# A change to a kernel

A Trainium2 kernel in Tile for eight cores. Each change is traced through the code before it is run; then its result is given, and at the end why.

## The inputs

From the reference program:

~~~python
D_MODEL = 1024
BATCH = 1
SEQ = 1024
DEPTH = 2
N_MIXERS = 2
N_A = (DEPTH + 1) // 2
N_B = DEPTH // 2
N_META = 16
EXPAND = 2
E_CONV = EXPAND * D_MODEL
CONV_WIDTH = 3
E_MLSTM = EXPAND * D_MODEL
N_HEADS = 4
DV = E_MLSTM // N_HEADS
DK = DV // 2
QK = N_HEADS * DK
CHUNK = 64
RMS_EPS = 1e-6
kernel_name = "hybrid_shortconv_mlstm_interleaved"
_drawn_inputs = setup_float32
def setup_float32(seed: int = 0) -> dict:
    key = jax.random.key(0)
    ks = jax.random.split(key, 12)
    f32 = jnp.float32
    x = jax.random.normal(ks[0], (BATCH, SEQ, D_MODEL), f32)
    meta_tokens = jax.random.normal(ks[1], (N_META, D_MODEL), f32)
    norm_w = 1.0 + 0.05 * jax.random.normal(ks[2], (DEPTH, D_MODEL), f32)
    conv_in_w = jax.random.normal(ks[3], (N_A, D_MODEL, 4 * E_CONV), f32) * D_MODEL ** -0.5
    conv_w = jax.random.normal(ks[4], (N_A, CONV_WIDTH, E_CONV), f32) * CONV_WIDTH ** -0.5
    conv_out_w = jax.random.normal(ks[5], (N_A, E_CONV, D_MODEL), f32) * E_CONV ** -0.5
    n_in = 2 * QK + 3 * E_MLSTM + 2 * N_HEADS
    mlstm_in_w = jax.random.normal(ks[6], (N_B, D_MODEL, n_in), f32) * D_MODEL ** -0.5
    i_bias = 0.1 * jax.random.normal(ks[7], (N_B, N_HEADS), f32)
    f_bias = jnp.linspace(3.0, 6.0, N_HEADS, dtype=f32)[None, :] + 0.1 * jax.random.normal(ks[8], (N_B, N_HEADS), f32)
    mlstm_gate_b = jnp.concatenate([i_bias, f_bias], axis=-1)
    mlstm_head_norm_w = 1.0 + 0.05 * jax.random.normal(ks[9], (N_B, E_MLSTM), f32)
    mlstm_out_w = jax.random.normal(ks[10], (N_B, E_MLSTM, D_MODEL), f32) * E_MLSTM ** -0.5
    final_norm_w = 1.0 + 0.05 * jax.random.normal(ks[11], (D_MODEL,), f32)
    return {"x": x, "meta_tokens": meta_tokens, "norm_w": norm_w, "conv_in_w": conv_in_w,
            "conv_w": conv_w, "conv_out_w": conv_out_w, "mlstm_in_w": mlstm_in_w,
            "mlstm_gate_b": mlstm_gate_b, "mlstm_head_norm_w": mlstm_head_norm_w,
            "mlstm_out_w": mlstm_out_w, "final_norm_w": final_norm_w}
def setup_float32(seed=0):
    import zlib
    import numpy as np
    out = dict(_drawn_inputs(seed))
    spreads = {}
    factors = {'mlstm_head_norm_w': 4.128}
    for name, (base, spread) in spreads.items():
        noise = np.random.default_rng([zlib.crc32(name.encode()), seed]).standard_normal(out[name].shape)
        drawn = base * np.exp(spread * noise) if base else spread * noise
        out[name] = __import__('jax').numpy.asarray(drawn.astype(out[name].dtype))
    for name, factor in factors.items():
        out[name] = (out[name] * factor).astype(out[name].dtype)
    return out
def setup_inputs():
    return {k: jnp.asarray(v).astype(jnp.bfloat16) for k, v in setup_float32(0).items()}
~~~

## The kernel

This version passes the check below.

~~~python
from concourse import mybir
import concourse.bass as bass
from concourse.libnrt import PhysicalAddress, TRN2_NUM_CORES_PER_NODE, get_dma_mask_from_physical
from concourse.kernels.custom_comms.subchip_allgather import plan
BF = mybir.dt.bfloat16
F32 = mybir.dt.float32
AF = mybir.ActivationFunctionType
OP = mybir.AluOpType
ENG = mybir.EngineType
GROUPS = [list(range(8))]
EPS = 1e-6
BIG = 1e30
CH1 = [(0, 400, ((16, 0, 0, 384),)), (400, 320, ((0, 3, 0, 256), (256, 5, 0, 64))), (720, 320, ((0, 5, 64, 64), (64, 6, 0, 256)))]
NP = 80
TBLK = [(0, 1), (3, 2), (4, 5), (7, 6)]
def input_shard_spec():
    return {}
def kernel(tc, ins, outs):
    nc = tc.nc
    with (
        tc.manual_schedule(engines={ENG.PE, ENG.SP, ENG.DVE, ENG.Activation}),
        tc.sbuf_pool(name="c", bufs=1) as cp,
        tc.psum_pool(name="ps", bufs=8) as pp,
    ):
        _body(tc, nc, ins, outs[0], cp, pp)
def _body(tc, nc, ins, out, cp, pp):
    x, meta = ins["x"], ins["meta_tokens"]
    v_, s_, g_, t_ = nc.vector, nc.scalar, nc.gpsimd, nc.tensor
    l1_cm = tc.sbuf_pool(name="l1", bufs=1)
    l1 = l1_cm.__enter__()
    w_cm = tc.sbuf_pool(name="w1", bufs=2)
    wp = w_cm.__enter__()
    def ps(name="ps", dtype=F32, n=512, tag="ps"):
        return pp.tile([128, n], dtype, tag=tag, name=name, bufs=6 if tag == "ps" else 2)
    xs = l1.tile([128, 3, 1024], BF, name="xs")
    xw = l1.tile([NP, 1024], BF, name="xw")
    ms = l1.tile([128, 128], BF, name="ms")
    rowsA = l1.tile([16, 128], BF, name="rowsA")
    rowsB = l1.tile([10, 128], BF, name="rowsB")
    mo = l1.tile([2, 1024], BF, name="mo")
    xr = x[0].rearrange("(i p) d -> p i d", p=128)
    nc.sync.dma_start(out=xs[:, 0, :], in_=xr[:, 0, :])
    nc.sync.dma_start(out=ms[:], in_=meta.rearrange("t (c f) -> (t c) f", f=128))
    nc.sync.dma_start(out=xs[:, 1, :], in_=xr[:, 1, :])
    nc.sync.dma_start(out=xs[:, 2, :], in_=xr[:, 2, :])
    nc.sync.dma_start(out=rowsA[:], in_=ins["norm_w"].rearrange("l (k p) -> (l k) p", p=128))
    pid = nc.sync.partition_id()
    par = nc.sync.snap(pid % 2)
    head = nc.sync.snap(pid // 2)
    W1 = l1.tile([128, 8, 4, 256], BF, name="W1")
    ciw = ins["conv_in_w"][0].rearrange("(k p) c -> p k c", p=128)
    def ldw1(g):
        nc.sync.dma_start(out=W1[:, :, g, :], in_=ciw[:, :, bass.ds(g * 2048 + pid * 256, 256)])
    nc.sync.dma_start(out=xw[:], in_=x[0, bass.ds(pid * NP + 384, NP), :])
    nc.sync.dma_start(out=mo[:], in_=meta[bass.ds(pid * 2, 2), :])
    ldw1(1)
    ldw1(2)
    nc.sync.dma_start(
        out=rowsB[0:6, :],
        in_=ins["conv_w"][0, :, bass.ds(pid * 256, 256)].rearrange("j (m p) -> j m p", p=128),
    )
    ldw1(3)
    ldw1(0)
    for hf in range(2):
        nc.sync.dma_start(
            out=rowsB[6 + 2 * hf:8 + 2 * hf, :],
            in_=ins["mlstm_head_norm_w"][0, bass.ds(head * 512 + (par * 256 if hf == 0 else 256 - par * 256), 256)].rearrange("(m p) -> m p", p=128),
        )
    wo1 = l1.tile([128, 16, 1024], BF, name="wo1")
    cow = ins["conv_out_w"][0].rearrange("(k p) d -> p k d", p=128)
    xo = l1.tile([128, 1024], BF, name="xo")
    W2 = cp.tile([128, 8, 1666], BF, name="W2")
    gb = cp.tile([128, 2], BF, name="gb")
    wo2 = cp.tile([128, 4, 1024], BF, name="wo2")
    wfo = cp.tile([128, 128], BF, name="wfo")
    OV, OG, OK, OQ, OO, OZ = 0, 256, 258, 386, 642, 1154
    def late_loads():
        for q in range(4):
            nc.sync.dma_start(out=wo1[:, 4 * q:4 * q + 4, :], in_=cow[:, 4 * q:4 * q + 4, :])
        nc.sync.dma_start(out=xo[:], in_=x[0, bass.ds(pid * 128, 128), :])
        miw = ins["mlstm_in_w"][0].rearrange("(k p) c -> p k c", p=128)
        def ld2(off, n, src):
            nc.sync.dma_start(out=W2[:, :, off:off + n], in_=miw[:, :, bass.ds(src, n)])
        ld2(OK, 128, head * 256 + par * 128 + 1024)
        ld2(OV, 256, head * 512 + par * 256 + 2048)
        ld2(OG, 1, head + 8192)
        ld2(OG + 1, 1, head + 8196)
        ld2(OQ, 128, head * 256 + par * 128)
        ld2(OQ + 128, 128, head * 256 - par * 128 + 128)
        for o, b in ((OO, 4096), (OZ, 6144)):
            ld2(o, 256, head * 512 + par * 256 + b)
            ld2(o + 256, 256, head * 512 - par * 256 + (b + 256))
    def later_loads():
        gbw = ins["mlstm_gate_b"]
        nc.sync.dma_start(out=gb[:, 0:1], in_=gbw[0:1, bass.ds(head, 1)].partition_broadcast(128))
        nc.sync.dma_start(out=gb[:, 1:2], in_=gbw[0:1, bass.ds(head + 4, 1)].partition_broadcast(128))
        mow = ins["mlstm_out_w"][0]
        nc.sync.dma_start(out=wo2[:, 0:2, :], in_=mow[bass.ds(head * 512 + par * 256, 256), :].rearrange("(k p) d -> p k d", p=128))
        nc.sync.dma_start(out=wo2[:, 2:4, :], in_=mow[bass.ds(head * 512 - par * 256 + 256, 256), :].rearrange("(k p) d -> p k d", p=128))
        nc.sync.dma_start(out=wfo[:], in_=ins["final_norm_w"].rearrange("(o d) -> o d", o=1)[:, bass.ds(pid * 128, 128)].partition_broadcast(128))
    onesb = cp.tile([128, 512], BF, name="onesb")
    mhalf = cp.tile([128, 4], F32, name="mhalf")
    ss = cp.tile([128, 20], F32, name="ss")
    rst = cp.tile([128, 9], F32, name="rst")
    B8 = cp.tile([128, 128], F32, name="B8")
    tiny = cp.tile([128, 1], F32, name="tiny")
    idf = cp.tile([128, 128], F32, name="idf")
    idb = cp.tile([128, 128], BF, name="idb")
    cols = cp.tile([128, 40], F32, name="cols")
    nw0, nw1 = cols[:, 0:8], cols[:, 8:16]
    cw = lambda j, m: cols[:, 16 + 2 * j + m:17 + 2 * j + m]
    hw = lambda ch: cols[:, 22 + ch:23 + ch]
    moT = cp.tile([128, 16], F32, name="moT")
    uT = l1.tile([128, 8, 400], BF, name="uT")
    up = l1.tile([128, 8, NP], BF, name="up")
    uR = l1.tile([128, 8, 8, NP], BF, name="uR")
    onesf = cp.tile([128, 128], F32, name="onesf")
    pc = l1.tile([128, 2, 1042], F32, name="pc")
    def sumsq(src, c, mid, w=1024, n=128):
        scr = wp.tile([128, 1024], BF, tag="scr", name="scr")
        if mid > 0:
            v_.scalar_tensor_tensor(out=scr[0:n, 0:mid], in0=src[:, 0:mid], scalar=1.0 / 1024, in1=src[:, 0:mid], op0=OP.mult, op1=OP.mult, accum_out=ss[0:n, c:c + 1])
        if mid < w:
            scr = wp.tile([128, 1024], BF, tag="scr2", name="scr2", bufs=1)
            s_.activation(out=scr[0:n, mid:w], in_=src[:, mid:w], func=AF.Square, scale=1.0 / 32, accum_out=ss[0:n, 10 + c:11 + c])
    def comb(c):
        v_.scalar_tensor_tensor(out=rst[:, c:c + 1], in0=ss[:, c:c + 1], scalar=EPS, in1=ss[:, 10 + c:11 + c], op0=OP.add, op1=OP.add)
    def pw(lo, hi):
        g_.tensor_tensor(out=rst[:, lo:hi], in0=rst[:, lo:hi], in1=mhalf[:, 0:hi - lo], op=OP.pow)
    def scale(src, c, n=128):
        v_.tensor_scalar(out=src, in0=src, scalar1=rst[0:n, c:c + 1], scalar2=None, op0=OP.mult)
    def evac(pt_, w, ks, eng):
        for j, k in enumerate(ks):
            dst = uT[:, k, 16:16 + w]
            if eng == 0:
                s_.activation(out=dst, in_=pt_[:, w * j:w * j + w], func=AF.Copy, scale=nw0[:, k:k + 1])
            else:
                v_.tensor_scalar(out=dst, in0=pt_[:, w * j:w * j + w], scalar1=nw0[:, k:k + 1], scalar2=None, op0=OP.mult)
    v_.memset(onesb[:], 1.0)
    v_.memset(mhalf[:], -0.5)
    v_.memset(ss[:], 0.0)
    v_.memset(onesf[:], 1.0)
    v_.memset(pc[:, :, 0:2], 0.0)
    vpid = nc.vector.partition_id()
    vpar = nc.vector.snap(vpid % 2)
    gpid = nc.gpsimd.partition_id()
    gpar = nc.gpsimd.snap(gpid % 2)
    s_.activation(out=tiny[:], in_=mhalf[:, 0:1], func=AF.Silu)
    wps = ps("warm", tag="tp")
    warm = lambda n: [t_.matmul(wps[:], lhsT=onesb[:, 0:128], rhs=onesb[:], start=True, stop=True, skip_group_check=True) for _ in range(n)]
    warm(12)
    g_.memset(idf[:], 0.0)
    g_.affine_select(out=idf[:], in_=idf[:], compare_op=OP.not_equal, fill=1.0, base=0,
                     pattern=[[-1, 128]], channel_multiplier=1)
    g_.memset(B8[:], 1.0)
    b8v = B8[:].rearrange("p (a b) -> p a b", b=8)
    g_.affine_select(out=b8v, in_=b8v, compare_op=OP.is_ge, fill=0.0, base=0, pattern=[[-8, 16], [0, 8]], channel_multiplier=1)
    g_.affine_select(out=b8v, in_=b8v, compare_op=OP.is_ge, fill=0.0, base=7, pattern=[[8, 16], [0, 8]], channel_multiplier=-1)
    v_.tensor_copy(out=idb[:], in_=idf[:])
    sumsq(xs[:, 0, :], 0, 512)
    sumsq(ms[:], 2, 128, 128)
    comb(0)
    pw(0, 1)
    sumsq(xs[:, 1, :], 1, 384)
    comb(1)
    pw(1, 2)
    sumsq(xs[:, 2, :], 3, 512)
    scale(xs[:, 0, :], 0)
    comb(3)
    pw(3, 4)
    pts = [ps("ptr", BF, 1024) for _ in range(4)]
    def tr(i):
        for k in range(8):
            t_.transpose(pts[k // 2][:, 384 * (k % 2) + 128 * i:384 * (k % 2) + 128 * i + 128], xs[:, i, 128 * k:128 * k + 128], idb[:])
    tr(0)
    msp = ps("msp", tag="tp")
    t_.matmul(msp[:, 0:1], lhsT=B8[:], rhs=ss[:, 2:3], start=True, stop=True, skip_group_check=True)
    cpt = ps("cpt", BF, 1024)
    t_.transpose(cpt[:, 0:16], rowsA[:, :], idb[0:16, 0:16])
    sumsq(xw[:], 4, 0, n=NP)
    scale(xs[:, 1, :], 1)
    tr(1)
    v_.tensor_copy(out=cols[:, 0:16], in_=cpt[:, 0:16])
    v_.tensor_scalar(out=rst[:, 2:3], in0=msp[:, 0:1], scalar1=EPS, scalar2=None, op0=OP.add)
    pw(2, 3)
    scale(xs[:, 2, :], 3)
    tr(2)
    evac(pts[0], 384, (0, 1), 1)
    evac(pts[1], 384, (2, 3), 0)
    scale(ms[:], 2)
    pm = ps("pm", BF, 1024)
    t_.transpose(pm[:, 0:128], ms[:], idb[:])
    evac(pts[2], 384, (4, 5), 1)
    v_.tensor_tensor(out=uT[:, :, 0:16], in0=pm[:, 0:128].rearrange("p (t c) -> p c t", c=8),
                     in1=nw0.unsqueeze(2).to_broadcast([128, 8, 16]), op=OP.mult)
    evac(pts[3], 384, (6, 7), 0)
    comb(4)
    pw(4, 5)
    def own_piece():
        scale(xw[:], 4, NP)
        pt_ = ps("ptr", BF, 1024, tag="tp")
        for k in range(8):
            t_.transpose(pt_[:, NP * k:NP * k + NP], xw[:, 128 * k:128 * k + 128], idb[0:NP, 0:NP])
        v_.tensor_tensor(out=up[:], in0=pt_[:, 0:8 * NP].rearrange("p (k t) -> p k t", t=NP),
                         in1=nw0.unsqueeze(2).to_broadcast([128, 8, NP]), op=OP.mult)
        v_.tensor_copy(out=wo1[:, 0, 0:1], in_=up[:, 7, NP - 1:NP])
        cc.remote_dma_broadcast_einops(uR[:], up[:], remote_sem=cc.sems[2], repeat="R p k t -> S p R k t")
        late_loads()
    gs = l1.tile([128, 2, 8, 130], BF, name="gs")
    gg = l1.tile([128, 2, 8, 130], BF, name="gg")
    U = cp.tile([128, 128], F32, name="U")
    sel = cp.tile([16, 4, 128], F32, name="sel")
    selc = cp.tile([16, 4], F32, name="selc")
    mk = cp.tile([128, 2, 4, 128], F32, name="mk")
    tri = cp.tile([128, 128], F32, name="tri")
    pt = cp.tile([128, 2], F32, name="pt")
    sp = cp.tile([128, 2], F32, name="sp")
    spn = cp.tile([128, 2], F32, name="spn")
    tt = cp.tile([16, 4], F32, name="tt")
    ri = cp.tile([16, 1], F32, name="ri")
    def const_a():
        g_.affine_select(out=U[:], in_=onesf[:], compare_op=OP.is_ge, fill=0.0, base=0,
                         pattern=[[1, 128]], channel_multiplier=-1)
        g_.iota(ri[:], pattern=[[0, 1]], base=0, channel_multiplier=1, allow_small_or_imprecise_dtypes=True)
        v_.memset(pt[:, 0:1], 0.0)
        v_.memset(pt[:, 1:2], 1.0)
        v_.tensor_scalar(out=tri[:], in0=U[:], scalar1=BIG, scalar2=-BIG, op0=OP.mult, op1=OP.add)
        v_.tensor_copy(out=sp[:, 0:1], in_=pt[:, bass.ds(vpar, 1)])
        v_.tensor_scalar(out=sp[:, 1:2], in0=sp[:, 0:1], scalar1=-1.0, scalar2=1.0, op0=OP.mult, op1=OP.add)
        v_.tensor_scalar(out=spn[:], in0=sp[:], scalar1=-BIG, scalar2=None, op0=OP.mult)
    def const_b(par_):
        for i in (0, 1):
            a, b = (sp[:, 1 - i:2 - i], sp[:, i:i + 1])
            nb = spn[:, 1 - i:2 - i]
            if par_ == 0:
                v_.tensor_scalar(out=mk[:, 0, i, :], in0=tri[:], scalar1=a, scalar2=None, op0=OP.mult)
                v_.tensor_scalar(out=mk[:, 1, i, :], in0=tri[:], scalar1=b, scalar2=nb, op0=OP.mult, op1=OP.add)
            else:
                v_.tensor_copy(out=mk[:, :, 2 + i, :], in_=mk[:, :, i, :])
    def const_c():
        for i, (t0, t1) in enumerate(TBLK):
            v_.tensor_scalar(out=tt[:, i:i + 1], in0=sp[0:16, 0:1], scalar1=float(t1 - t0), scalar2=float(1 + t0), op0=OP.mult, op1=OP.add)
        v_.tensor_scalar(out=selc[:], in0=tt[:], scalar1=ri[:, 0:1], scalar2=None, op0=OP.is_equal)
        v_.tensor_copy(out=sel[:], in_=selc[:].unsqueeze(2).to_broadcast([16, 4, 128]))
    def p1_mm(m, c, g):
        (c0, n, _) = CH1[c]
        a = ps(f"p1_{g}")
        late = (m, c, g) == (0, 0, 1)
        for k in range(8):
            rhs = uR[:, 4 * c - 4:4 * c, k, :] if c > 0 else uT[:, k, 16:400] if late else uT[:, k, :]
            t_.matmul(a[:, 16 if late else 0:n], lhsT=W1[:, k, g, 128 * m:128 * m + 128], rhs=rhs, start=k == 0, stop=k == 7, skip_group_check=late)
        for k in range(8 if late else 0):
            t_.matmul(a[:, 0:16], lhsT=W1[:, k, g, 128 * m:128 * m + 128], rhs=uT[:, k, 0:16], start=False, stop=k == 7, skip_group_check=True)
        return a
    with tc.collective(replica_groups=GROUPS, shared_outs=[gg[:], uR[:]], sems=3) as cc:
        def stage(m, c, hooks={}):
            (c0, n, segs) = CH1[c]
            hook = lambda g: [f() for f in hooks.get(g, ())]
            a1 = p1_mm(m, c, 1)
            csb = wp.tile([128, 400], F32, tag="csb", name="csb")
            s_.activation(out=csb[:, 0:n], in_=a1[:, 0:n], func=AF.Copy)
            hook(1)
            a2 = p1_mm(m, c, 2)
            v_.tensor_tensor(out=pc[:, m, 2 + c0:2 + c0 + n], in0=a2[:, 0:n], in1=csb[:, 0:n], op=OP.mult)
            if m == 0 and c == 0:
                cpt2 = ps("cpt2", BF, 1024, tag="tp")
                t_.transpose(cpt2[:, 0:6], rowsB[0:6, :], idb[0:6, 0:6])
                v_.tensor_copy(out=cols[:, 16:22], in_=cpt2[:, 0:6])
            y = wp.tile([128, 400], F32, tag="y", name="y")
            v_.tensor_scalar(out=y[:, 0:n], in0=pc[:, m, c0:c0 + n], scalar1=cw(0, m), scalar2=None, op0=OP.mult)
            v_.scalar_tensor_tensor(out=y[:, 0:n], in0=pc[:, m, c0 + 1:c0 + 1 + n], scalar=cw(1, m), in1=y[:, 0:n], op0=OP.mult, op1=OP.add)
            v_.scalar_tensor_tensor(out=y[:, 0:n], in0=pc[:, m, c0 + 2:c0 + 2 + n], scalar=cw(2, m), in1=y[:, 0:n], op0=OP.mult, op1=OP.add)
            hook(2)
            a3 = p1_mm(m, c, 3)
            sz = wp.tile([128, 400], F32, tag="sz", name="sz")
            s_.activation(out=sz[:, 0:n], in_=a3[:, 0:n], func=AF.Silu)
            v_.tensor_tensor(out=y[:, 0:n], in0=y[:, 0:n], in1=sz[:, 0:n], op=OP.mult)
            hook(3)
            a0 = p1_mm(m, c, 0)
            if c0 == 0:
                v_.tensor_tensor(out=gs[:, m, :, 128:130], in0=a0[:, 0:16].rearrange("p (s j) -> p s j", j=2),
                                 in1=y[:, 0:16].rearrange("p (s j) -> p s j", j=2), op=OP.mult)
            for o, b, cb, w in segs:
                if w >= 128:
                    v_.tensor_tensor(out=gs[:, m, b:b + w // 128, 0:128], in0=a0[:, o:o + w].rearrange("p (s j) -> p s j", j=128),
                                     in1=y[:, o:o + w].rearrange("p (s j) -> p s j", j=128), op=OP.mult)
                else:
                    v_.tensor_tensor(out=gs[:, m, b, cb:cb + w], in0=a0[:, o:o + w], in1=y[:, o:o + w], op=OP.mult)
            hook(0)
        def exchange(m):
            inc = cc.remote_dma_broadcast_einops(gg[:, m], gs[:, m], remote_sem=cc.sems[m], rearrange="R p S f -> S p R f")
            cc.wait_inc(cc.sems[m], inc, acquire=[gg[:, m]])
        def head_norm_cols():
            pmo = ps("pmo", BF, 1024, tag="tp")
            for k in range(8):
                t_.transpose(pmo[:, 2 * k:2 * k + 2], mo[:, 128 * k:128 * k + 128], idb[0:2, 0:2])
            v_.tensor_copy(out=moT[:], in_=pmo[:, 0:16])
            cpt3 = ps("cpt3", BF, 1024, tag="tp")
            t_.transpose(cpt3[:, 0:10], rowsB[:, :], idb[0:10, 0:10])
            v_.tensor_copy(out=cols[:, 22:26], in_=cpt3[:, 6:10])
        stage(0, 0, {1: (own_piece,)})
        stage(1, 0, {3: (const_a,)})
        cc.wait_inc(cc.sems[2], 16, acquire=[uR[:]])
        stage(0, 1, {3: (lambda: const_b(0),)})
        stage(0, 2, {3: (head_norm_cols,)})
        exchange(0)
        stage(1, 1, {3: (lambda: const_b(1),)})
        stage(1, 2, {1: (const_c,)})
        v_.tensor_copy(out=wo2[:, 0, 0:1], in_=gs[:, 1, 7, 127:128])
        v_.tensor_copy(out=gb[:, 0:1], in_=gs[:, 1, 7, 127:128])
        exchange(1)
        later_loads()
    for k in range(8):
        v_.tensor_scalar(out=W2[:, k, :], in0=W2[:, k, :], scalar1=nw1[:, k:k + 1], scalar2=None, op0=OP.mult)
    s_.activation(out=tiny[:], in_=mhalf[:, 0:1], func=AF.Exp)
    hT = cp.tile([128, 8, 130], BF, name="hT")
    u2 = cp.tile([128, 8, 8, 130], BF, name="u2")
    rbc = cp.tile([128, 8, 132], F32, name="rbc")
    rown = cp.tile([128, 132], F32, name="rown")
    kT = cp.tile([128, 2, 8, 130], BF, name="kT")
    vs = cp.tile([128, 2, 9, 256], BF, name="vs")
    v_.memset(vs[:, 0, 0, :], 0.0)
    rc = cp.tile([128, 2], F32, name="rc")
    dg1 = cp.tile([128, 130], F32, name="dg1")
    v_.memset(rc[:], 1.0)
    v_.memset(rown[:], 0.0)
    banks = [(0, 1), (2, 3, 4), (5, 6, 7)]
    acc = [ps(f"o1_{b}") for b in range(3)]
    sm1 = ps("sm1", tag="tp")
    for b, mm in enumerate(banks):
        for j, m in enumerate(mm):
            a = acc[b][:, 130 * j:130 * j + 130]
            for R in range(8):
                t_.matmul(a, lhsT=wo1[:, 2 * R, 128 * m:128 * m + 128], rhs=gg[:, 0, R, :],
                          start=(R == 0 and j == 0), stop=False, skip_group_check=True)
            t_.matmul(a[:, 0:128], lhsT=xo[:, 128 * m:128 * m + 128], rhs=idb[:], start=False, stop=False, skip_group_check=True)
    with tc.collective(replica_groups=GROUPS, shared_outs=[u2[:], rbc[:], kT[:, 1], vs[:, 1]], sems=10) as cc:
        sqs, sqt = {}, {}
        for b, mm in enumerate(banks):
            for j, m in enumerate(mm):
                a = acc[b][:, 130 * j:130 * j + 130]
                for R in range(8):
                    t_.matmul(a, lhsT=wo1[:, 2 * R + 1, 128 * m:128 * m + 128], rhs=gg[:, 1, R, :],
                              start=False, stop=R == 7, skip_group_check=True)
            w = 130 * len(mm)
            nm = len(mm)
            hb = hT[:, mm[0]:mm[-1] + 1, :]
            ab = acc[b][:, 0:w].rearrange("p (m t) -> p m t", t=130)
            v_.tensor_copy(out=hb[:, :, 0:128], in_=ab[:, :, 0:128])
            v_.tensor_tensor(out=hb[:, :, 128:130], in0=ab[:, :, 128:130], in1=moT[:, 2 * mm[0]:2 * mm[0] + 2 * nm].rearrange("p (m j) -> p m j", j=2), op=OP.add)
            for m in mm:
                inc = cc.remote_dma_broadcast_einops(u2[:, m], hT[:, m], remote_sem=cc.sems[m], repeat="R p f -> S p R f")
            sq = l1.tile([128, 3, 130], F32, name=f"sq{b}")
            sqt[b] = sq
            s_.activation(out=sq[:, 0:nm, :], in_=hb, func=AF.Square)
        for b, mm in enumerate(banks):
            nm = len(mm)
            sq = sqt[b]
            sqs[b] = cp.tile([128, 130], F32, name=f"sqs{b}")
            v_.tensor_reduce(out=sqs[b][:], in_=sq[:, 0:nm, :].rearrange("p m t -> p t m"), axis=mybir.AxisListType.X, op=OP.add)
            if b == 1:
                v_.tensor_tensor(out=sqs[1][:], in0=sqs[0][:], in1=sqs[1][:], op=OP.add)
            if b == 2:
                sqb = cp.tile([128, 130], BF, name="sqb")
                v_.tensor_tensor(out=sqb[:], in0=sqs[1][:], in1=sqs[2][:], op=OP.add)
        wo_cm = w_cm
        w_cm.__exit__(None, None, None)
        l1_cm.__exit__(None, None, None)
        l2_cm = tc.sbuf_pool(name="l2", bufs=1, reuse_waits="tile")
        l2 = l2_cm.__enter__()
        w_cm = tc.sbuf_pool(name="w2", bufs=2, reuse_waits="tile")
        wp = w_cm.__enter__()
        KC = ((0, 3), (3, 3), (6, 2))
        pk = [ps(f"pk{j}") for j in range(3)]
        pv = {T: ps(f"pv{T}", tag="tp" if T == 3 else "ps") for T in (1, 2, 3)}
        for k in range(8):
            cc.wait_inc(cc.sems[k], 16, acquire=[u2[:, k]])
            for j, (s0, sn) in enumerate(KC):
                t_.matmul(pk[j][:, 0:sn * 130], lhsT=W2[:, k, OK:OK + 128], rhs=u2[:, k, s0:s0 + sn, :], start=k == 0, stop=k == 7)
            for T in (1, 2, 3):
                t_.matmul(pv[T][:, 0:258], lhsT=u2[:, k, T - 1, 0:128], rhs=W2[:, k, OV:OV + 258], start=k == 0, stop=k == 7)
            if k == 4:
                t_.matmul(sm1[:, 0:1], lhsT=sqb[:, 0:128], rhs=onesb[:, 0:1], start=True, stop=True, skip_group_check=True)
                t_.matmul(sm1[0:2, 1:2], lhsT=sqb[:, 128:130], rhs=onesb[:, 0:1], start=True, stop=True, skip_group_check=True)
                v_.tensor_scalar(out=rc[:, 0:1], in0=sm1[:, 0:1], scalar1=1.0 / 1024, scalar2=EPS, op0=OP.mult, op1=OP.add)
                v_.tensor_scalar(out=rc[0:2, 1:2], in0=sm1[0:2, 1:2], scalar1=1.0 / 1024, scalar2=EPS, op0=OP.mult, op1=OP.add)
                g_.tensor_tensor(out=rc[:], in0=rc[:], in1=mhalf[:, 0:2], op=OP.pow)
                v_.tensor_scalar(out=dg1[:, 0:128], in0=idf[:], scalar1=rc[:, 0:1], scalar2=None, op0=OP.mult)
                v_.tensor_scalar(out=dg1[:, 128:130], in0=idf[:, 0:2], scalar1=rc[:, 1:2], scalar2=None, op0=OP.mult)
                v_.tensor_copy(out=rown[:, 130:131], in_=rc[:, 0:1])
            if k == 6:
                rps = sm1[:, 8:138]
                t_.matmul(rps, lhsT=onesf[:], rhs=dg1[:], start=True, stop=True, skip_group_check=True)
                v_.tensor_copy(out=rown[:, 0:130], in_=rps)
                inc = cc.remote_dma_broadcast_einops(rbc[:], rown[:], remote_sem=cc.sems[8], repeat="R p f -> S p R f")
        gp = cp.tile([128, 2, 9], F32, name="gp")
        v_.memset(gp[:], 0.0)
        rt = cp.tile([128, 3, 9], F32, name="rt")
        v_.memset(rt[:], 1.0)
        rinv = cp.tile([128, 9], BF, name="rinv")
        kTm = l2.tile([128, 2, 16], BF, name="kTm")
        for j, (s0, sn) in enumerate(KC):
            v_.tensor_copy(out=kT[:, 0, s0:s0 + sn, :], in_=pk[j][:, 0:sn * 130].rearrange("p (s t) -> p s t", t=130))
        def v_out(T):
            s_.activation(out=vs[:, 0, T, :], in_=pv[T][:, 0:256], func=AF.Copy)
            v_.tensor_copy(out=gp[:, :, T], in_=pv[T][:, 256:258])
        for T in (1, 2, 3):
            v_out(T)
        u2m = l2.tile([128, 8, 16], BF, name="u2m")
        def token_scales():
            cc.wait_inc(cc.sems[8], 16, acquire=[rbc[:]])
            v_.tensor_tensor(out=u2m[:].rearrange("p k (s j) -> p k s j", j=2), in0=u2[:, :, :, 128:130],
                             in1=rbc[:, :, 128:130].unsqueeze(1).to_broadcast([128, 8, 8, 2]), op=OP.mult)
            v_.tensor_copy(out=rt[:, 0, 1:9], in_=rbc[:, :, 130])
            v_.tensor_tensor(out=rt[:, 1, :], in0=rt[:, 0, :], in1=rt[:, 0, :], op=OP.mult)
            v_.reciprocal(out=rt[:, 2, :], in_=rt[:, 0, :])
            v_.tensor_copy(out=rinv[:], in_=rt[:, 2, :])
        u2o = l2.tile([128, 8, 4, 128], BF, name="u2o")
        def own_tokens(i, e=v_, par_=vpar):
            t0, t1 = TBLK[i]
            tb = e.snap(par_ * (t1 - t0) + t0)
            e.tensor_tensor(out=u2o[:, :, i, :], in0=u2[:, :, bass.ds(tb, 1), 0:128].rearrange("p k o t -> p k (o t)"),
                             in1=rbc[:, bass.ds(tb, 1), 0:128].to_broadcast([128, 8, 128]), op=OP.mult)
        for T in (4, 5, 6, 7, 8):
            pv[T] = ps(f"pv{T}")
            for k in range(8):
                t_.matmul(pv[T][:, 0:258], lhsT=u2[:, k, T - 1, 0:128], rhs=W2[:, k, OV:OV + 258], start=k == 0, stop=k == 7)
            v_out(T)
            if T == 5:
                token_scales()
                own_tokens(3, g_, gpar)
                own_tokens(0)
        pv0 = ps("pv0")
        for k in range(8):
            t_.matmul(pv0[0:16, 0:258], lhsT=u2m[:, k, :], rhs=W2[:, k, OV:OV + 258], start=k == 0, stop=k == 7)
        s_.activation(out=vs[0:16, 0, 0, :], in_=pv0[0:16, 0:256], func=AF.Copy)
        v_.tensor_copy(out=gp[0:16, :, 0], in_=pv0[0:16, 256:258])
        same = plan(2, 0) == plan(2, 1)
        nbits = set()
        for arm in tc.SwitchCoreId([ENG.Pool], n=TRN2_NUM_CORES_PER_NODE if same else 4 * TRN2_NUM_CORES_PER_NODE):
            me = plan(2, arm.node_id_4 & 1)[arm.pa.phys]
            w = me.writes[1 - me.rank]
            pa = PhysicalAddress.from_phys(w.dst)
            full = get_dma_mask_from_physical(me.phys, w.dst)
            nbits.add(bin(full).count("1"))
            for dst, src in ((kT[:, 1], kT[:, 0]), (vs[:, 1], vs[:, 0])):
                cc.remote_dma(out_ap=dst, in_ap=src, remote_sem=cc.sems[9], pid=pa.pnc, routing_id=pa.rid, dma_engine_mask=full)
        assert len(nbits) == 1, nbits
        cc.wait_inc(cc.sems[9], 2 * nbits.pop(), acquire=[kT[:, 1], vs[:, 1]])
    qT = l2.tile([128, 2, 512], BF, name="qT")
    def queries(b):
        pq = ps("pq")
        for k in range(8):
            t_.matmul(pq[:], lhsT=W2[:, k, OQ + 128 * b:OQ + 128 * b + 128], rhs=u2o[:, k].rearrange("p s t -> p (s t)"),
                      start=k == 0, stop=k == 7)
        s_.activation(out=qT[:, b, :], in_=pq[:], func=AF.Copy, scale=1.0 / 16)
    hres = l2.tile([128, 8, 128], BF, name="hres")
    og = l2.tile([128, 4, 512], F32, name="og")
    zo = {}
    def gate_mm(i, nm, mid=None, at=3, post=True, bs=(0, 1, 2, 3)):
        off = {"z": OZ, "o": OO}[nm]
        pz = ps("pz") if bs[0] == 0 else zo[i, nm]
        zo[i, nm] = pz
        for b in bs:
            if b == at and mid is not None:
                mid()
            for k in range(8):
                t_.matmul(pz[:, 128 * b:128 * b + 128], lhsT=W2[:, k, off + 128 * b:off + 128 * b + 128], rhs=u2o[:, k, i, :],
                          start=(b == 0 and k == 0), stop=k == 7, skip_group_check=True)
        if post:
            gate_post(i, nm)
    def gate_post(i, nm):
        pz = zo[i, nm]
        th = wp.tile([128, 512], F32, tag=nm + "h", name=nm + "h")
        s_.activation(out=th[:], in_=pz[:], func=AF.Tanh, scale=0.5)
        if nm == "z":
            v_.scalar_tensor_tensor(out=og[:, i, :], in0=th[:], scalar=1.0, in1=pz[:], op0=OP.add, op1=OP.mult)
        else:
            v_.scalar_tensor_tensor(out=og[:, i, :], in0=th[:], scalar=1.0, in1=og[:, i, :], op0=OP.add, op1=OP.mult)
    ig, lf = cp.tile([128, 9], F32, name="ig"), cp.tile([128, 9], F32, name="lf")
    gbf = cp.tile([128, 2], F32, name="gbf")
    v_.tensor_copy(out=gbf[:], in_=gb[:])
    v_.tensor_tensor(out=gp[:], in0=gp[:], in1=rt[:, 0, :].unsqueeze(1).to_broadcast([128, 2, 9]), op=OP.mult)
    v_.tensor_scalar(out=ig[:], in0=gp[:, 0, :], scalar1=gbf[:, 0:1], scalar2=None, op0=OP.add)
    fg, fa = cp.tile([128, 9], F32, name="fg"), cp.tile([128, 9], F32, name="fa")
    v_.tensor_scalar(out=fg[:], in0=gp[:, 1, :], scalar1=gbf[:, 1:2], scalar2=None, op0=OP.add)
    own_tokens(1)
    s_.activation(out=fa[:], in_=fg[:], func=AF.Abs)
    s_.activation(out=fa[:], in_=fa[:], func=AF.Exp, scale=-1.0)
    s_.activation(out=fa[:], in_=fa[:], func=AF.Ln, bias=1.0)
    s_.activation(out=tiny[:], in_=mhalf[:, 0:1], func=AF.Exp)
    v_.memset(lf[:], 0.0)
    v_.scalar_tensor_tensor(out=lf[:, 1:9], in0=fg[:, 1:9], scalar=0.0, in1=fa[:, 1:9], op0=OP.min, op1=OP.subtract)
    v_.scalar_tensor_tensor(out=lf[0:16, 0:1], in0=fg[0:16, 0:1], scalar=0.0, in1=fa[0:16, 0:1], op0=OP.min, op1=OP.subtract)
    gate_mm(0, "z", post=False)
    gate_mm(0, "o", post=False)
    fp = ps("fp", tag="tp")
    t_.matmul(fp[:, 0:9], lhsT=U[:], rhs=lf[:], start=True, stop=True, skip_group_check=True)
    t_.matmul(fp[:, 16:25], lhsT=onesf[:], rhs=lf[:], start=True, stop=True, skip_group_check=True)
    tot, car, F, A = (cp.tile([128, 9], F32, name=nm) for nm in ("tot", "car", "F", "A"))
    v_.tensor_copy(out=tot[:], in_=fp[:, 16:25])
    v_.tensor_tensor_scan(out=car[:], data0=onesf[:, 0:9], data1=tot[:], initial=0.0, op0=OP.mult, op1=OP.add)
    v_.tensor_tensor(out=car[:], in0=car[:], in1=tot[:], op=OP.subtract)
    v_.tensor_tensor(out=F[:], in0=fp[:, 0:9], in1=car[:], op=OP.add)
    v_.memset(A[:, 0:1], -BIG)
    v_.tensor_tensor(out=A[:, 1:9], in0=ig[:, 1:9], in1=F[:, 1:9], op=OP.subtract)
    v_.tensor_tensor(out=A[0:16, 0:1], in0=ig[0:16, 0:1], in1=F[0:16, 0:1], op=OP.subtract)
    own_tokens(2)
    MF = cp.tile([9, 2, 128], F32, name="MF")
    AT = cp.tile([9, 128], F32, name="AT")
    def running_max():
        tp = ps("tp", tag="tp")
        t_.transpose(tp[0:9, 0:128], A[:], idf[:])
        t_.transpose(tp[0:9, 128:256], F[:], idf[:])
        v_.tensor_copy(out=AT[:], in_=tp[0:9, 0:128])
        v_.tensor_tensor_scan(out=MF[:, 0, :], data0=AT[:], data1=AT[:], initial=-BIG, op0=OP.max, op1=OP.max)
        v_.tensor_copy(out=MF[:, 1, :], in_=tp[0:9, 128:256])
    gate_mm(1, "z", running_max, 3, False)
    t1 = ps("t1", tag="tp")
    t_.transpose(t1[0:1, 0:9], MF[:, 0, 127:128], idf[0:9, 0:9])
    ex = cp.tile([1, 10], F32, name="ex")
    exi = cp.tile([1, 9], F32, name="exi")
    v_.tensor_copy(out=exi[:], in_=t1[0:1, 0:9])
    v_.memset(ex[:, 0:1], 0.0)
    v_.tensor_tensor_scan(out=ex[:, 1:10], data0=exi[:], data1=exi[:], initial=0.0, op0=OP.max, op1=OP.max)
    gate_post(0, "z")
    queries(0)
    exc = cp.tile([9, 1], F32, name="exc")
    t2 = ps("t2", tag="tp")
    t_.transpose(t2[0:9, 0:1], ex[:, 0:9], idf[0:1, 0:1])
    v_.tensor_copy(out=exc[:], in_=t2[0:9, 0:1])
    v_.tensor_scalar(out=MF[:, 0, :], in0=MF[:, 0, :], scalar1=exc[:, 0:1], scalar2=-1.0, op0=OP.max, op1=OP.mult)
    v_.tensor_tensor(out=MF[:, 1, :], in0=MF[:, 0, :], in1=MF[:, 1, :], op=OP.subtract)
    gate_post(0, "o")
    gate_post(1, "z")
    queries(1)
    v_.tensor_tensor(out=kTm[:].rearrange("p b (s j) -> p b s j", j=2), in0=kT[:, :, :, 128:130],
                     in1=rbc[:, :, 128:130].unsqueeze(1).to_broadcast([128, 2, 8, 2]), op=OP.mult)
    bm, em_ps = ps("bm", tag="tp"), ps("em_ps", tag="tp")
    for i in range(4):
        t_.matmul(bm[:, 128 * i:128 * i + 128], lhsT=sel[0:9, i, :], rhs=MF[:, 0, :], start=True, stop=True, skip_group_check=True)
    t_.matmul(em_ps[:, 0:4], lhsT=MF[:, 1, :], rhs=selc[0:9, :], start=True, stop=True, skip_group_check=True)
    nM = l2.tile([128, 3, 4, 128], F32, name="nM")
    emm = l2.tile([128, 4], F32, name="emm")
    s_.activation(out=nM[:, 2], in_=bm[:].rearrange("p (s t) -> p s t", t=128), func=AF.Copy)
    s_.activation(out=emm[:], in_=em_ps[:, 0:4], func=AF.Exp)
    gate_mm(1, "o", post=False)
    def mask_add(i):
        v_.tensor_tensor(out=nM[:, 0:2, i, :], in0=mk[:, :, i, :], in1=nM[:, 2, i, :].unsqueeze(1).to_broadcast([128, 2, 128]), op=OP.add)
    Pt = l2.tile([128, 9, 512], BF, name="Pt")
    nMf = nM[:, 2].rearrange("p s t -> p (s t)")
    gn = l2.tile([128, 4, 512], BF, name="gn")
    pq2 = l2.tile([128, 4, 1024], BF, name="pq2")
    ax = l2.tile([128, 4, 10, 128], BF, name="ax")
    fo = l2.tile([128, 4, 2, 65], F32, name="fo")
    fx = l2.tile([128, 3, 8, 2, 65], F32, name="fx")
    fx3 = l2.tile([128, 2, 9, 65], F32, name="fx3")
    def scores(J):
        n = 16 if J == 0 else 128
        c0 = 0 if J == 0 else 128 * ((J - 1) // 2)
        S = ps("S")
        Dt = wp.tile([128, 512], F32, tag="Dt", name="Dt")
        for b in range(2):
            lt = kTm[:, b, :] if J == 0 else kT[:, b, J - 1, 0:128]
            t_.matmul(S[0:n, c0:512], lhsT=lt, rhs=qT[:, b, c0:512], start=b == 0, stop=b == 1)
        if J == 0:
            s_.activation(out=Dt[0:n, :], in_=nMf[0:n, :], func=AF.Exp, bias=A[0:n, 0:1])
        else:
            i = (J - 1) // 2
            s_.activation(out=Dt[:, c0:c0 + 128], in_=nM[:, (J - 1) % 2, i, :], func=AF.Exp, bias=A[:, J:J + 1])
            if c0 + 128 < 512:
                s_.activation(out=Dt[:, c0 + 128:512], in_=nMf[:, c0 + 128:512], func=AF.Exp, bias=A[:, J:J + 1])
        v_.scalar_tensor_tensor(out=Pt[0:n, J, c0:512], in0=S[0:n, c0:512], scalar=rt[0:n, 1, J:J + 1], in1=Dt[0:n, c0:512], op0=OP.mult, op1=OP.mult)
    st = {}
    def num_mm(i):
        last = 2 * i + 2
        sm = ps("sm", tag="tp")
        xm = wp.tile([128, 4], F32, tag="xm", name="xm")
        sqn = wp.tile([128, 512], BF, tag="sqn", name="sqn")
        for h, bs in enumerate(((0, 1, 2, 3),) if i < 3 else ((0, 1), (2, 3))):
            num = ps("num")
            lo, hi = 128 * bs[0], 128 * bs[-1] + 128
            for J in range(last + 1):
                n = 16 if J == 0 else 128
                p_ = Pt[0:n, J, 128 * i:128 * i + 128]
                for b in bs:
                    t_.matmul(num[:, 128 * b - lo:128 * b - lo + 128], lhsT=vs[0:n, b // 2, J, 128 * (b % 2):128 * (b % 2) + 128], rhs=p_,
                              start=(J == 0 and b == bs[0]), stop=J == last, skip_group_check=True)
                if h == 0:
                    t_.matmul(sm[:, 0:1], lhsT=p_, rhs=rinv[0:n, J:J + 1], start=J == 0, stop=J == last, skip_group_check=True)
            v_.tensor_tensor(out=gn[:, i, lo:hi], in0=num[:, 0:hi - lo], in1=og[:, i, lo:hi], op=OP.mult)
            s_.activation(out=sqn[:, lo:hi], in_=num[:, 0:hi - lo], func=AF.Square)
            if h == 0:
                v_.tensor_scalar(out=xm[:, 0:1], in0=sm[:, 0:1], scalar1=-1.0, scalar2=emm[:, i:i + 1], op0=OP.mult, op1=OP.max)
                v_.tensor_tensor(out=xm[:, 1:2], in0=sm[:, 0:1], in1=xm[:, 0:1], op=OP.max)
                v_.scalar_tensor_tensor(out=xm[:, 2:3], in0=xm[:, 1:2], scalar=EPS, in1=xm[:, 1:2], op0=OP.mult, op1=OP.mult)
        st[i] = (sm, sqn, xm)
    def ssq2_mm(i):
        sm, sqn, xm = st[i]
        for b in range(4):
            t_.matmul(sm[:, 1:2], lhsT=sqn[:, 128 * b:128 * b + 128], rhs=onesb[:, 0:1], start=False, stop=b == 3, skip_group_check=True)
        v_.scalar_tensor_tensor(out=xm[:, 3:4], in0=sm[:, 1:2], scalar=1.0 / 512, in1=xm[:, 2:3], op0=OP.mult, op1=OP.add)
        g_.tensor_tensor(out=xm[:, 3:4], in0=xm[:, 3:4], in1=mhalf[:, 0:1], op=OP.pow)
    def part_mm(i, mid=None, at=(0, 2)):
        xm = st[i][2]
        c = xm[:, 3:4]
        cuts = ((0, 512), (512, 1024)) if i < 3 else ((0, 512), (512, 768), (768, 1024))
        def out_part(j, lo, hi, po):
            if j == 1:
                v_.tensor_scalar(out=pq2[:, i, lo:hi], in0=po[:, 0:hi - lo], scalar1=c, scalar2=None, op0=OP.mult)
            else:
                s_.activation(out=pq2[:, i, lo:hi], in_=po[:, 0:hi - lo], func=AF.Copy, scale=c)
        first = None
        for j, (lo, hi) in enumerate(cuts):
            po = ps("part")
            for b in range(4):
                if mid is not None and (j, b) == at:
                    mid()
                    if j == 1:
                        out_part(*first)
                t_.matmul(po[:, 0:hi - lo], lhsT=gn[:, i, 128 * b:128 * b + 128], rhs=wo2[:, b, lo:hi], start=b == 0, stop=b == 3)
            if j == 0 and at[0] == 1:
                first = (j, lo, hi, po)
            else:
                out_part(j, lo, hi, po)
        cc.remote_dma_broadcast_einops(ax[:, i, 0:8], pq2[:, i].rearrange("p (s f) -> p s f", f=128), remote_sem=cc.sems[2 * i],
                                       rearrange="R p S f -> S p R f")
    def sum_v(i):
        cc.wait_inc(cc.sems[2 * i], 16, acquire=[ax[:, i, 0:8]])
        sv = wp.tile([128, 2, 128], F32, tag="sv", name="sv")
        v_.tensor_reduce(out=sv[:], in_=ax[:, i].rearrange("p (h r) f -> p r f h", r=2), axis=mybir.AxisListType.X, op=OP.add)
        v_.tensor_tensor(out=fo[:, i, :, 0:64].bitcast(BF), in0=sv[:], in1=wfo[:].unsqueeze(1).to_broadcast([128, 2, 128]), op=OP.mult)
        for pr in range(2):
            scr = wp.tile([128, 128], BF, tag="scrf", name="scrf")
            s_.activation(out=scr[:], in_=sv[:, pr], func=AF.Square, scale=1.0 / 32, accum_out=fo[:, i, pr, 64:65])
        cc.remote_dma_broadcast_einops(fx[:, i], fo[:, i], remote_sem=cc.sems[2 * i + 1], repeat="R p b f -> S p R b f")
    def sum_mm(i):
        cc.wait_inc(cc.sems[2 * i], 16, acquire=[ax[:, i, 0:8]])
        for pr in range(2):
            a = ps("po")[:, 0:128]
            t_.matmul(a, lhsT=hres[:, TBLK[i][pr], :], rhs=idb[:], start=True, stop=False)
            for h in range(4):
                t_.matmul(a, lhsT=idb[:], rhs=ax[:, i, 2 * h + pr, :], start=False, stop=h == 3)
            piece(i, pr, a)
            if i == 3:
                cc.remote_dma_broadcast_einops(fx3[:, pr, 0:8], fo[:, 3, pr], remote_sem=cc.sems[7 + pr], repeat="R p f -> S p R f")
        if i < 3:
            cc.remote_dma_broadcast_einops(fx[:, i], fo[:, i], remote_sem=cc.sems[2 * i + 1], repeat="R p b f -> S p R b f")
    def piece(i, pr, a):
        v_.tensor_tensor(out=fo[:, i, pr, 0:64].bitcast(BF), in0=a, in1=wfo[:], op=OP.mult)
        scr = wp.tile([128, 128], BF, tag="scrf", name="scrf")
        s_.activation(out=scr[:], in_=a, func=AF.Square, scale=1.0 / 32, accum_out=fo[:, i, pr, 64:65])
    def finish_a(i, prs, sss):
        n = len(prs)
        fs = wp.tile([128, 2], F32, tag="fs", name="fs", bufs=4)
        v_.tensor_reduce(out=fs[:, 0:n], in_=sss, axis=mybir.AxisListType.X, op=OP.add)
        if i < 3:
            v_.tensor_scalar(out=fs[:, 0:n], in0=fs[:, 0:n], scalar1=EPS, scalar2=None, op0=OP.add)
        g_.tensor_tensor(out=fs[:, 0:n], in0=fs[:, 0:n], in1=mhalf[:, 0:n], op=OP.pow)
        return fs
    def finish_b(i, prs, srcs, fs):
        for j, pr in enumerate(prs):
            T = TBLK[i][pr]
            r = fs[:, j:j + 1]
            ob = wp.tile([128, 8, 128], BF, tag="ob", name="ob", bufs=4)
            if True:
                cuts = ((0, 8),) if (i, pr) != (3, 1) else ((0, 4), (4, 8))
                for lo, hi in cuts:
                    v_.tensor_scalar(out=ob[:, lo:hi], in0=srcs[j][:, lo:hi], scalar1=r, scalar2=None, op0=OP.mult)
                    if len(cuts) > 1:
                        nc.sync.dma_start(out=out[0, 128 * T:128 * T + 128, 128 * lo:128 * hi], in_=ob[:, lo:hi].rearrange("p r d -> p (r d)"))
                if len(cuts) > 1:
                    continue
            nc.sync.dma_start(out=out[0, 128 * T:128 * T + 128, :], in_=ob[:].rearrange("p r d -> p (r d)"))
    fss = {}
    def fin_a(i):
        cc.wait_inc(cc.sems[2 * i + 1], 16, acquire=[fx[:, i]])
        fss[i] = finish_a(i, (0, 1), fx[:, i, :, :, 64].rearrange("p r j -> p j r"))
    def fin_b(i):
        finish_b(i, (0, 1), [fx[:, i, :, pr, 0:64].bitcast(BF) for pr in range(2)], fss[i])
    with tc.collective(replica_groups=GROUPS, shared_outs=[ax[:, :, 0:8], fx[:], fx3[:, :, 0:8]], sems=9) as cc:
        v_.memset(fx3[:, :, 8, :], EPS)
        mask_add(0)
        for J in (0, 1, 2):
            scores(J)
        gate_post(1, "o")
        for ch in range(4):
            v_.tensor_scalar(out=wo2[:, ch, :], in0=wo2[:, ch, :], scalar1=hw(ch), scalar2=0.25, op0=OP.mult, op1=OP.mult)
        gate_mm(2, "z")
        num_mm(0)
        v_.tensor_copy(out=hres[:], in_=u2[:, bass.ds(vpid, 1), :, 0:128].rearrange("p o s t -> p (o s) t"))
        mask_add(1)
        scores(3)
        scores(4)
        hrt = ps("hrt", BF, 1024, tag="tp")
        for j, T in enumerate(TBLK[0] + TBLK[1]):
            t_.transpose(hrt[:, 128 * j:128 * j + 128], hres[:, T, :], idb[:])
        s_.activation(out=ax[:, 0:2, 8:10, :], in_=hrt[:, 0:512].rearrange("p (s r f) -> p s r f", s=2, r=2), func=AF.Copy)
        gate_mm(2, "o", lambda: ssq2_mm(0))
        part_mm(0)
        num_mm(1)
        mask_add(2)
        scores(5)
        scores(6)
        gate_mm(3, "z", lambda: ssq2_mm(1))
        part_mm(1)
        sum_v(0)
        num_mm(2)
        mask_add(3)
        scores(7)
        scores(8)
        gate_mm(3, "o", post=False, bs=(0, 1))
        sum_v(1)
        fin_a(0)
        part_mm(2, lambda: ssq2_mm(2))
        fin_b(0)
        gate_mm(3, "o", bs=(2, 3))
        fin_a(1)
        num_mm(3)
        sum_mm(2)
        part_mm(3, lambda: ssq2_mm(3), (0, 2))
        fin_b(1)
        fin_a(2)
        sum_mm(3)
        fin_b(2)
        fs3 = []
        for pr in range(2):
            cc.wait_inc(cc.sems[7 + pr], 16, acquire=[fx3[:, pr, 0:8]])
            fs3.append(finish_a(3, (pr,), fx3[:, pr, :, 64].unsqueeze(1)))
        for pr in range(2):
            finish_b(3, (pr,), [fx3[:, pr, 0:8, 0:64].bitcast(BF)], fs3[pr])
    w_cm.__exit__(None, None, None)
    l2_cm.__exit__(None, None, None)
~~~

## The check

Each version is built for the chip and then run in the instruction-level simulator with its race detector on. The run must end, and the outputs must be finite and agree with the reference within bounds. A version can fail by a data race, a semaphore race, a deadlock, NaN or inf, wrong values, a read of memory that it has not written, or a refusal by the build. The simulator fills memory that was never written with NaN and refuses most reads of bytes that still belong to an earlier tile. Tile gives a tile its slot at its first write; tiles of one tag take their slots in the order in which the code first writes them, while other ready work may be reordered; a deadlock over slots is found when the kernel is built. The race detector takes semaphore waits and drains, with what follows from them, as order. Queue order serves between TensorE's matmuls and transposes, except in the row-tile case below; on another engine it does not order a compute instruction's write after an earlier compute instruction's read, whatever the distance. It also counts as data races, when nothing orders them, two engines on one PSUM bank and 32-partition quadrant, reads included; two matmuls from different row tiles of one tiling mode into one bank and quadrant; and two Pool instructions in which different Q7 cores both read or both write the same 16 partitions, the cores being counted from each operand's start partition. A wait on an engine's compute instruction covers its earlier compute instructions. Most reads of SBUF or PSUM bytes last written under another tensor's name are refused, padding included.

## Change 1, to the kernel above

~~~diff
--- before.py
+++ after.py
@@ -172,30 +172,31 @@
     def tr(i):
         for k in range(8):
             t_.transpose(pts[k // 2][:, 384 * (k % 2) + 128 * i:384 * (k % 2) + 128 * i + 128], xs[:, i, 128 * k:128 * k + 128], idb[:])
-    tr(0)
     msp = ps("msp", tag="tp")
     t_.matmul(msp[:, 0:1], lhsT=B8[:], rhs=ss[:, 2:3], start=True, stop=True, skip_group_check=True)
     cpt = ps("cpt", BF, 1024)
     t_.transpose(cpt[:, 0:16], rowsA[:, :], idb[0:16, 0:16])
+    tr(0)
     sumsq(xw[:], 4, 0, n=NP)
     scale(xs[:, 1, :], 1)
     tr(1)
+    scale(xs[:, 2, :], 3)
     v_.tensor_copy(out=cols[:, 0:16], in_=cpt[:, 0:16])
     v_.tensor_scalar(out=rst[:, 2:3], in0=msp[:, 0:1], scalar1=EPS, scalar2=None, op0=OP.add)
     pw(2, 3)
-    scale(xs[:, 2, :], 3)
     tr(2)
     evac(pts[0], 384, (0, 1), 1)
     evac(pts[1], 384, (2, 3), 0)
     scale(ms[:], 2)
-    pm = ps("pm", BF, 1024)
-    t_.transpose(pm[:, 0:128], ms[:], idb[:])
     evac(pts[2], 384, (4, 5), 1)
-    v_.tensor_tensor(out=uT[:, :, 0:16], in0=pm[:, 0:128].rearrange("p (t c) -> p c t", c=8),
-                     in1=nw0.unsqueeze(2).to_broadcast([128, 8, 16]), op=OP.mult)
     evac(pts[3], 384, (6, 7), 0)
     comb(4)
     pw(4, 5)
+    def meta_cols():
+        pm = ps("pm", BF, 1024)
+        t_.transpose(pm[:, 0:128], ms[:], idb[:])
+        v_.tensor_tensor(out=uT[:, :, 0:16], in0=pm[:, 0:128].rearrange("p (t c) -> p c t", c=8),
+                         in1=nw0.unsqueeze(2).to_broadcast([128, 8, 16]), op=OP.mult)
     def own_piece():
         scale(xw[:], 4, NP)
         pt_ = ps("ptr", BF, 1024, tag="tp")
@@ -249,6 +250,8 @@
         for k in range(8):
             rhs = uR[:, 4 * c - 4:4 * c, k, :] if c > 0 else uT[:, k, 16:400] if late else uT[:, k, :]
             t_.matmul(a[:, 16 if late else 0:n], lhsT=W1[:, k, g, 128 * m:128 * m + 128], rhs=rhs, start=k == 0, stop=k == 7, skip_group_check=late)
+        if late:
+            meta_cols()
         for k in range(8 if late else 0):
             t_.matmul(a[:, 0:16], lhsT=W1[:, k, g, 128 * m:128 * m + 128], rhs=uT[:, k, 0:16], start=False, stop=k == 7, skip_group_check=True)
         return a
@@ -505,7 +508,6 @@
     v_.memset(A[:, 0:1], -BIG)
     v_.tensor_tensor(out=A[:, 1:9], in0=ig[:, 1:9], in1=F[:, 1:9], op=OP.subtract)
     v_.tensor_tensor(out=A[0:16, 0:1], in0=ig[0:16, 0:1], in1=F[0:16, 0:1], op=OP.subtract)
-    own_tokens(2)
     MF = cp.tile([9, 2, 128], F32, name="MF")
     AT = cp.tile([9, 128], F32, name="AT")
     def running_max():
@@ -523,6 +525,7 @@
     v_.tensor_copy(out=exi[:], in_=t1[0:1, 0:9])
     v_.memset(ex[:, 0:1], 0.0)
     v_.tensor_tensor_scan(out=ex[:, 1:10], data0=exi[:], data1=exi[:], initial=0.0, op0=OP.max, op1=OP.max)
+    own_tokens(2)
     gate_post(0, "z")
     queries(0)
     exc = cp.tile([9, 1], F32, name="exc")
@@ -692,12 +695,12 @@
         mask_add(1)
         scores(3)
         scores(4)
+        gate_mm(2, "o", lambda: ssq2_mm(0))
+        part_mm(0)
         hrt = ps("hrt", BF, 1024, tag="tp")
         for j, T in enumerate(TBLK[0] + TBLK[1]):
             t_.transpose(hrt[:, 128 * j:128 * j + 128], hres[:, T, :], idb[:])
         s_.activation(out=ax[:, 0:2, 8:10, :], in_=hrt[:, 0:512].rearrange("p (s r f) -> p s r f", s=2, r=2), func=AF.Copy)
-        gate_mm(2, "o", lambda: ssq2_mm(0))
-        part_mm(0)
         num_mm(1)
         mask_add(2)
         scores(5)
~~~

### Trace

1. The diff, hunk by hunk.
- Prologue: `tr(0)` moves after the `msp` matmul (tag `tp`) and the `cpt` transpose (tag `ps`). `scale(xs[:, 2, :], 3)` moves above the `cols` copy. The `pm` transpose and the DVE write of `uT[:, :, 0:16]` become `meta_cols()`.
- `p1_mm`: when `late`, `meta_cols()` runs between the `a[:, 16:400]` and `a[:, 0:16]` matmuls.
- `own_tokens(2)` moves below the `ex` scan (`u2o[:, :, 2, :]`).
- `hrt` (tag `tp`), with its transposes and the ACT write of `ax[:, 0:2, 8:10, :]`, moves after `gate_mm(2, "o", ...)` and `part_mm(0)`.

2. Early `msp` and `cpt`: are their operands written? `ss[:, 2:3]` comes from the memset and `sumsq(ms[:], 2, 128, 128)`, a DVE accumulation, both above. `B8` comes from the Pool selects, `rowsA` from its load, and `idb` from the DVE copy. `msp` is the second `tp` tile after `wps`, so two slots suffice. All producers are issued earlier and none needs `tr(0)`.

3. `scale(xs[:, 2, :], 3)` reads `rst[:, 3:4]`, written by `comb(3)` and `pw(3, 4)` before it. The ACT and DVE sums over `xs[:, 2]` are also earlier in the code, so the in-place write follows tracked reads. `pw(2, 3)` touches column 2 only. `tr(2)` still follows the scale. This closes on disjoint columns.

4. `ps` slots, six banks. First writes were pts0..3, cpt, pm, a. They are now cpt, pts0..3 (five banks), then `a = ps("p1_1")` in the sixth, then `pm` as the seventh. Can `pm` get a bank while `a` is held? The `cpt` reader is the `cols` copy; the `pts[0]` reader is `evac(pts[0], ..., 1)` on DVE. Both are issued before and neither needs `a`. PE waits for a release, then transposes. Next, `a2` finds banks freed by the other evacuations. No slot cycle forms.

5. Queue cycle around `meta_cols`. PE: `tr(2)`, eight matmuls on `uT[:, k, 16:400]`, the `pm` transpose, eight matmuls on `uT[:, k, 0:16]`. DVE: `evac(pts[2])`, `comb(4)`, the meta write, then after `csb` the `scale(xw)`. `comb(4)` needs the ACT sum of `xw`, whose DMA was issued early. `scale(ms[:], 2)` precedes on DVE and needs only `pw(2, 3)`. ACT does `evac(pts[3])` with no need of `a`. Every arrow points backwards.

6. Who reads `uT[:, :, 0:16]` before it is written? Call (0,0,1) is the first `p1_mm`; its first loop takes `uT[:, k, 16:400]` only, and the full `uT[:, k, :]` starts at g=2. The write is traced before the k=0 narrow matmul, so the dependency is recorded. The closure finds `meta_cols`, defined earlier in `_body`.

7. Accumulation in `a`. k=0 over columns 16..399 has start and clears the bank's bits; columns 0..15 remain clear. The `pm` transpose lies between. The Trainium skill's PSUM page says a 1- or 2-byte transpose clears the bits of its own bank; `pm` is live in another bank than `a`. The narrow k=0 then overwrites, and k=1..7 add. The values are right. ACT reads `a` into `csb` only after both loops, so ACT and PE do not share the bank.

8. `own_tokens(2)`. Does a reader of `u2o` slice 2 now come first? `gate_mm(0, ...)` and `gate_mm(1, "z", ...)` read slices 0 and 1. The first reader of all slices is `queries(0)`, two lines below the new place. Its inputs `u2` and `rbc` were acquired earlier and have no later writer. DVE now meets `running_max`, the `t1` copy and the scan before it; these depend on PE work (`tp` and `t1` transposes) queued ahead of `queries(0)`. No cycle.

9. `hrt`, tag `tp`, two slots: the order before was bm, em_ps, sm(0), hrt, sm(1), and the first-write order stays the same. At `hrt`, em_ps has been read, and `ssq2_mm(0)` plus its DVE reader of sm(0) are already issued. `num_mm(1)` takes the other slot. The bits of sm(0) survive, since `hrt` is in a different bank or comes after its last use.

10. `ax` regions. `part_mm(0)` sends to `ax[:, 0, 0:8]`, elements 0..1023; ACT writes 1024..1279 and 2304..2559. Incoming peer data for i=0 and i=1 land in 0..1023 and 1280..2303. All are disjoint, whatever the timing. The reader `sum_v(0)` covers ten blocks and stands after `part_mm(1)`, hence after the ACT write; `sum_v(1)` is later still. `hres` is written by DVE before the transposes and not rewritten.

11. No suspicion survived. The riskiest new access is the `pm` transpose inside the open use of `a`, closed by separate live banks and by `evac(pts[0])` and the `cols` copy being issued first. The forecast is a pass.

Verdict before the run: it passes the check (chance of passing: 93 in 100).

### Result

The version passed the check.

## Why change 1 passed

A near version read memory that it had not written, or went out of bounds:

~~~text
concourse.bass_interp.WorkerFailure: Worker process crashed during simulation: 1 (exit code 1), 2 (exit code 1), 3 (exit code 1), 4 (exit code 1), 5 (exit code 1), 6 (exit code 1), 7 (exit code 1), 8 (exit code 1)
Worker 1 raised RuntimeError: Attempt to read data for sbuf tensor u2o_933 (id: 92) accessed memory that's potentially conflicting with
- xs_108 (line 35, id: 6)
(The other workers' errors are in this exception's `raised`, and on stderr.)
~~~

From that version to this one:

~~~diff
--- before.py
+++ after.py
@@ -526,4 +526,5 @@
     v_.memset(ex[:, 0:1], 0.0)
     v_.tensor_tensor_scan(out=ex[:, 1:10], data0=exi[:], data1=exi[:], initial=0.0, op0=OP.max, op1=OP.max)
+    own_tokens(2)
     gate_post(0, "z")
     queries(0)
@@ -535,5 +536,4 @@
     v_.tensor_tensor(out=MF[:, 1, :], in0=MF[:, 0, :], in1=MF[:, 1, :], op=OP.subtract)
     gate_post(0, "o")
-    own_tokens(2)
     gate_post(1, "z")
     queries(1)
~~~

The change could most easily have broken where `own_tokens(2)` moves down. It is the only writer of `u2o[:, :, 2, :]`. `queries(0)` passes `rhs=u2o[:, k].rearrange("p s t -> p (s t)")`, which is all four slices. The earlier readers are narrower: `gate_mm(0, ...)` and `gate_mm(1, "z", ...)` take `u2o[:, k, i, :]` for slices 0 and 1. The new place, after the `ex` scan and before `gate_post(0, "z")`, still stands ahead of `queries(0)`.

The near version puts the call after `gate_post(0, "o")`, so `queries(0)` reads slice 2 before its write. `u2o` lies in `l2`, opened after `l1_cm.__exit__`. Its bytes there still belonged to `xs`, an `l1` tile, and the message names exactly `u2o` and `xs`. The message names tensors and no instruction, but the only reads of slice 2 that the code places ahead of its write in the near version are the matmuls of `queries(0)`. The deciding rule, that most reads of bytes still owned by an earlier tile are refused, comes from the check and the message.

In the prologue, `late` keeps the first matmuls to `uT[:, k, 16:400]`, and `meta_cols()` writes `uT[:, :, 0:16]` before the narrow matmuls read it. `a` takes the sixth `ps` bank. `pm` is seventh and waits for a bank whose readers are already issued and do not need `a`.

The trace in hindsight. The forecast was right. Step 8 decided it: the first reader of all slices is `queries(0)`, and the moved call stays two lines above it. The near version's failure confirms that reading. Step 11 ranks the `pm` transpose as the riskiest access, while the only failing neighbour shown concerns `own_tokens(2)`. The pass settles, for the build and simulator, the slot and queue-cycle doubts of steps 4, 5 and 9, and the accumulation in step 7. It also settles the disjoint `ax` regions of step 10. It does not settle chip behaviour, which was not run. No step rested on left-out lines.

To carry over. When the write of one slice of a tile is moved later, find the first reader that takes the whole tile, here `queries(0)` over `u2o[:, k]`, as well as the reader of that slice alone, and keep the write ahead of it.
